# A change to a kernel

A Trainium2 kernel in raw Bass. Each change is traced through the code before it is run; then its result is given, and at the end why.

## The inputs

From the reference program:

~~~python
D_MODEL = 2048
BATCH = 1
SEQ = 256
DEPTH = 2
CHUNK = 64
N_EVEN = (DEPTH + 1) // 2
N_ODD = DEPTH // 2
DN_ALPHA = (2 * DEPTH) ** 0.25
DN_BETA = (8 * DEPTH) ** -0.25
LN_EPS = 1e-5
A_WIDTH = D_MODEL // 2
A_HEAD = 64
A_HEADS = A_WIDTH // A_HEAD
A_DECAY_LORA = 64
A_ICL_LORA = 64
A_GATE_LORA = 160
A_SIZES = (A_WIDTH, A_WIDTH, A_WIDTH, A_DECAY_LORA, A_ICL_LORA, A_GATE_LORA)
A_COLS = sum(A_SIZES)
A_GN_EPS = 64e-5
B_WIDTH = D_MODEL // 2
B_BLOCKS = 16
B_BLOCK = B_WIDTH // B_BLOCKS
B_CONV = 4
B_C = 8.0
B_COLS = 2 * B_WIDTH
EVEN_COLS = A_COLS + B_COLS
C_HEADS = 16
C_HEAD_DIM = 128
C_Q_RANK = 512
C_KV_RANK = 256
IDX_HEADS = 16
IDX_DIM = 64
TOPK_MAX = 256
Q_BLOCK = 128
ODD_SIZES = (C_Q_RANK, C_KV_RANK, IDX_DIM, IDX_HEADS)
ODD_COLS = sum(ODD_SIZES)
REL_BUCKETS = 32
REL_MAX_DIST = 128
D_FF = 5632
FFN_CONV = 3
PLE_DIM = 256
HEAD_DIM = 128
BLOCK = 128
WINDOW = 128
RMS_EPS = 1e-6
NEG_INF = -1e30
SWA_HEADS = 8
SWA_KV_HEADS = 2
MLA_HEADS = 4
MLA_V_DIM = 128
def setup_inputs(seed=0):
    out = dict(first_inputs(seed))
    for name, value in second_inputs(seed + 1).items():
        if name != "x":
            out[name + "_2"] = value
    return out
def setup_inputs(seed=0):
    import zlib
    import numpy as np
    out = dict(_drawn_inputs(seed))
    spreads = {}
    factors = {'rel_bias': 3.522,
     'ffn_conv_b': 5.077,
     'a_w2': 8.0,
     'a_a0': 6.912,
     'a_k_k': 8.0,
     'a_k_a': 8.0,
     'a_gn_g': 8.0,
     'a_gn_b': 8.0,
     'b_conv_b': 3.688,
     'b_b_r': 8.0,
     'b_b_i': 8.0,
     'c_q_norm': 8.0,
     'c_kv_norm': 8.0,
     'c_kidx_g': 8.0,
     'c_kidx_b': 8.0,
     'norm_g_2': 4.74,
     'swa_sink_2': 8.0,
     'mla_q_norm_2': 8.0,
     'mla_kv_norm_2': 8.0,
     'diff_subln_2': 8.0,
     'final_norm_2': 2.863}
    for name, (base, spread) in spreads.items():
        noise = np.random.default_rng([zlib.crc32(name.encode()), seed]).standard_normal(out[name].shape)
        drawn = base * np.exp(spread * noise) if base else spread * noise
        out[name] = __import__('jax').numpy.asarray(drawn.astype(out[name].dtype))
    for name, factor in factors.items():
        out[name] = (out[name] * factor).astype(out[name].dtype)
    return out
~~~

## The kernel

This version passes the check below. Parts that the changes do not touch are left out, as marked.

~~~python
from contextlib import ExitStack
import numpy as np
import concourse.bass as bass
from concourse import mybir
T = 256
P = 128
D = 2048
DT = D // P
DFF = 5632
FT = DFF // P
DEPTH = 2
ALPHA = float((2 * DEPTH) ** 0.25)
# ... lines 13 to 16 left out
R3 = 3
MB = 5
FC = 11
HHW = FT * T
SCR = 2 * (HHW + FC * 2 * P) - 2 * T
# ... lines 22 to 53 left out
UNITS = {"ea": (9, 1), "eb": (2, 1), "ec": (11, 1), "ev_out": (8, 1), "up0": (FT, 1), "down0": (8, 4), "pp0": (8, 0), "pg0": (8, 1),
# ... lines 55 to 58 left out
SPLIT = ["ea", "eb", "ec", "ev_out", "up0", "down0", "pg0", "od_in", "od_out", "up1", "down1", "pg1",
         "in20", "ib0", "out20", "in21", "ib1", "out21"]
WIDE = ["ea", "eb", "ec", "up0", "down0", "pg0", "od_in", "od_out", "up1", "down1", "pg1",
        "in20", "ib0", "out20", "in21", "ib1", "out21"]
# ... lines 63 to 65 left out
    for name, first, n in (("ea", 0, 9), ("eb", 9, 2), ("ec", 11, 11)):
# ... lines 67 to 78 left out
def mixer_jobs():
    order = []
    def add(name, n=1):
# ... lines 82 to 87 stand in the diff
    add("la", 4)
    add("ks")
# ... lines 90 to 92 left out
    for tt in range(2):
# ... lines 94 to 121 left out
    for key, n in (("sa2", 2), ("gnx0", 4), ("s2", 1), ("z2", 1), ("y2", 1), ("x3", 2), ("sa3", 2), ("z3", 1), ("y3", 1)):
# ... lines 123 to 129 left out
    for key in ("dq", "dkm", "dkv", "wt", "dc", "ct"):
# ... lines 131 to 160 left out
def build(nc, dram, out):
    F = mybir.dt.float32
# ... lines 163 to 166 left out
    JOB = mixer_jobs()
    PIECE0, UNIT0, STEP0 = {}, {}, {}
    piece_done = []
    HALF0 = {}
    g = u = s = halves = 0
    for name, n, _ in WEIGHTS:
        PIECE0[name], UNIT0[name], STEP0[name] = g, u, s
        if name in UNITS:
            units, per = UNITS[name]
            steps = 2 * n if name in SPLIT else max(n, units)
            if name in SPLIT:
                HALF0[name] = halves
                piece_done += [("w_lo", halves + 2 * (k + 1)) for k in range(n)]
                halves += 2 * n
# ... lines 181 to 187 stand in the diff
            piece_done.append(("mb_done", JOB[last] + 1))
        g += n
# ... lines 190 to 192 left out
    with ctx:
        def sb(name, words):
            return ctx.enter_context(nc.sbuf_tensor(name, [P, words], F))
# ... lines 196 to 209 left out
        FR = mybir.dt.float32r
        arena = nc.sbuf_base + (-nc.sbuf_base) % 32
        sb("arena", 2 * DT * T + SCR + 2 * T)
        X = DT * T
# ... lines 214 to 220 left out
        all_r = named("all_r", 0, 2 * X + SCR, FR)
        scrv = scr_r[:, :].rearrange("p (a t) -> p a t", t=T)
        allv = all_r[:, :].rearrange("p (a t) -> p a t", t=T)
        xav = xa[:, :].rearrange("p (a t) -> p a t", t=T)
        xbv = xb[:, :].rearrange("p (a t) -> p a t", t=T)
        bank = [ctx.enter_context(nc.psum_tensor(f"bank{i}", [P, 512], F)) for i in range(R3 + MB)]
        def tiles(at, n, t=T):
            return scr[:, at:at + n * t].rearrange("p (a t) -> p a t", t=t)
        def v(name, i=0, n=1):
            return vec[:, VCOL[name] + i:VCOL[name] + i + n]
        def m(name, w=128, at=0):
            return mat[:, MCOL[name] + at:MCOL[name] + at + w]
# ... lines 233 to 236 left out
        names = ["g_done", "mb_done", "in_vec", "in_mat", "in_x", "first_hi", "first_lo", "in_p", "in_bias", "bias_out", "out_done",
# ... lines 238 to 241 left out
                 "elem", "kb_tok", "tm", "mn", "nfin", "xq", "yq", "sq",
                 "gn_c", "gn_s", "gn_e", "gn_q", "gn_r", "zv_gate", "gate_g", "in_lg", "yb_hi", "yb_lo", "yb_done",
# ... lines 244 to 250 stand in the diff
        w_ready = [ctx.enter_context(nc.semaphore(f"w_ready{i}")) for i in range(R3)]
        bank_free = [ctx.enter_context(nc.semaphore(f"bank_free{i}")) for i in range(R3)]
# ... lines 253 to 256 left out
        def wt(g, kt, cols):
            return slot_of(g)[:, 0:kt * cols].rearrange("p (k n) -> p k n", n=cols)
        def unit_bank(u):
            return bank[u % R3]
        def job_bank(j):
            return bank[R3 + j % MB]
        def job_free(j):
            return mb_free[j % MB]
        def freed(j):
            return j // MB + 2
# ... lines 267 to 280 left out
        def steps_of(name):
            return 8 if name[:4] == "down" else 2
# ... lines 283 to 354 left out
        SV, RV = xtra[:, 4 * T:5 * T], xtra[:, 5 * T:6 * T]
# ... lines 356 to 361 left out
        WHI, WLO = ([spl_r[:, 4096 * h + o:4096 * h + o + 2048].rearrange("p (k n) -> p k n", n=P)
                     for h in range(2)] for o in (0, 2048))
        DHI, DLO = ([dsp_r[:, FC * P * (2 * h + o):FC * P * (2 * h + o + 1)].rearrange("p (k n) -> p k n", n=P)
# ... lines 365 to 370 left out
            return (tile + 22 if tile < 10 else tile - 10) if tile < 32 else tile
        def low_part(c):
# ... lines 373 to 378 stand in the diff
        def halves_of(name):
            return (DHI, DLO, FC) if name[:4] == "down" else (WHI, WLO, DT)
# ... lines 381 to 391 left out
        RHS = {name: (SOURCE[name], rtiles(all_r, hi), rtiles(all_r, lo)) for name, (hi, lo) in HI_LO.items()
               if name in SOURCE}
        RHS.update({"ev_out": (YT, rtiles(scr_r, 4864), rtiles(scr_r, 0)),
                    "pg0": (xav, rtiles(scr_r, 5632), rtiles(scr_r, 9728)),
                    "od_out": (QQ, rtiles(scr_r, 6144), rtiles(scr_r, 10240)),
                    "pg1": (xbv, rtiles(scr_r, 5632), rtiles(scr_r, 9728))})
        for l in range(2):
            RHS[f"out2{l}"] = (Y2, rtiles(scr_r, 0), rtiles(scr_r, 7680))
        FOLLOWS = {"pg0": ("od_in", None), "pg1": ("in20", 0), "out20": ("in21", 1), "out21": (None, 2)}
        def pair(name, kk):
            if name[:4] == "down":
                a, b = kk, FT + low_slot(kk)
                return scrv[:, a:b + 1:b - a, :]
            a, b = sorted(at_ // T + kk for at_ in HI_LO[name])
            if name not in SOURCE:
                a, b = a - 2 * X // T, b - 2 * X // T
                return scrv[:, a:b + 1:b - a, :]
            return allv[:, a:b + 1:b - a, :]
# ... lines 410 to 414 left out
        LN_NEXT = ("up0", "pg0", "up1", "pg1")
        def free_of(name, k):
            u = UNIT0[name] + k
            return bank_free[u % R3], 2 * (u // R3) + 4
        def freed_unit(name, k, half, i):
            u = wide_unit(name, k, half)
# ... lines 421 to 426 stand in the diff
            return UNIT0[name] + 2 * k + half
        def sums(b, name):
            low = low_side(name)
            return b[:, (1 - low) * T:(2 - low) * T], b[:, low * T:(low + 1) * T]
        SU = sumbuf[:, :].rearrange("p (b x t) -> p b x t", b=R3, x=2)
        @block.sync
        def _(sp):
            def first_quarters():
                for q in range(4):
                    part = slice(4 * T * q, 4 * T * (q + 1))
                    sp.dma_start(xa[:, part], dram["x"][:, part]).then_inc(x_part[q], 16)
                    sp.dma_start(slot_of(0)[:, part], dram["ea"][0][:, part])\
                        .then_inc(w_part[q] if q < 3 else w_ready[0], 16)
# ... lines 440 to 519 left out
                sp.dma_start(out[:, cols], xb[:, cols]).then_inc(S["out_done"], 16)
            sp.wait_ge(S["out_done"], 64)
# ... lines 522 to 528 stand in the diff
                def unit(k, i):
                    u = u0 + k
# ... lines 531 to 536 stand in the diff
                        for kk in tile_order:
                            mm(out_, WHI[half][:, kk, :], rlo[:, kk, :], start=False, stop=False)
                        pe.wait_ge(S["w_lo"], at(HALF0[name] + half + 1, k, i, 2))
                        for kk in range(DT):
                            one = mm(out_, WLO[half][:, kk, :], rhi[:, kk, :], start=False, stop=kk == DT - 1)
                        one.then_inc(S["g_done"], 1)
                if after:
                    for k in range(k0, UNITS[name][0]):
                        if name == "ev_out":
                            unit(k, 0)
                        elif k == 0 and name[:2] == "pg":
# ... lines 548 to 553 stand in the diff
                    for k in range(k0, UNITS[name][0]):
                        unit(k, 0)
                else:
                    rounds(pe, n_units or UNITS[name][0], unit)
            def moments(n, k):
# ... lines 559 to 562 left out
                for x in range(2):
                    one = mm(b[:, 0:T], m("ones"), SQB[:, k % 3, x * T:(x + 1) * T], start=k + x == 0,
                             stop=k + x == 8, skip_group_check=True)
                if k < 7:
                    one.then_inc(S["h_used"], 1)
                else:
                    done(one)
            def wide_half(name, k, half, i, first=False, count=1):
                _, rhi, rlo = RHS[name]
                u = wide_unit(name, k, half)
                b = unit_bank(u)
                main, low = sums(b, name)
                pe.wait_ge(bank_free[u % R3], i * 4 + (2 * (u // R3) + 2))
                pe.wait_ge(S["w_hi"], at(HALF0[name] + half + 1, k, i, 2))
                early = 12 if name[:4] == "out2" else DT
                def from_high(first_, last):
                    for kk in range(first_, last):
                        if kk % 4 == 0:
                            pe.wait_ge(S["r_hi"], 4 * R_SPLIT.index(name) + kk // 4 + 1)
                        mm(main, WHI[half][:, kk, :], rhi[:, kk, :], start=kk == 0, stop=False,
                           skip_group_check=True)
                def from_low(first_, last):
                    for kk in range(first_, last):
                        if kk % 4 == 0:
                            pe.wait_ge(S["r_lo"], 4 * R_SPLIT.index(name) + kk // 4 + 1)
                        last_ = mm(low, WHI[half][:, kk, :], rlo[:, kk, :], start=False, stop=False,
                                   skip_group_check=True)
                    return last_
                if first:
                    from_high(0, early)
                    from_low(0, early)
                    if early < DT:
                        from_high(early, DT)
                else:
                    for kk in range(DT):
                        mm(b[:, :], WHI[half][:, kk, :], pair(name, kk), start=kk == 0, stop=False,
                           skip_group_check=True)
                pe.wait_ge(S["w_lo"], at(HALF0[name] + half + 1, k, i, 2))
                for kk in range(DT):
                    one = mm(main, WLO[half][:, kk, :], rhi[:, kk, :], start=False, stop=kk == DT - 1,
                             skip_group_check=True)
                if first and early < DT:
                    one = from_low(early, DT)
                one.then_inc(S["g_done"], count)
# ... lines 607 to 647 stand in the diff
                both_halves(name, [b[0] for b in both], [b[1] for b in both], units)
            def wide(name, n_pieces=None, k0=0):
# ... lines 650 to 656 left out
                last = n_pieces or UNITS[name][0]
                if k0:
                    for k in range(k0 + 1, last):
# ... lines 660 to 666 stand in the diff
                        pe.wait_ge(S["hh_hi"], 6 * l + H_SPLIT[piece])
                        for half in range(2):
                            u = wide_unit(name, k, half)
                            b = unit_bank(u)
                            main, _ = sums(b, name)
# ... lines 672 to 677 stand in the diff
                                   start=piece + kk == 0, stop=False, skip_group_check=True)
                            pe.wait_ge(S["w_lo"], ready)
                            for kk in range(FC):
                                one = mm(main, DLO[half][:, kk, :], HHI[:, piece * FC + kk, :], start=False,
                                         stop=piece == 3 and kk == FC - 1, skip_group_check=True)
                            one.then_inc(S["g_done"], 1)
# ... lines 684 to 686 left out
            def resident(name, k, u, pairs, stepper):
                pe.wait_ge(bank_free[u % R3], 2 * (u // R3) + 2)
# ... lines 689 to 692 left out
                one.then_inc(S["g_done"], 1)
            def arrived(name, k=0):
                g = PIECE0[name] + k
                pe.wait_ge(w_ready[g % R3], 16 * (g // R3 + 1))
            def open_job(key):
                j = JOB[key]
                pe.wait_ge(job_free(j), j // MB + 1)
                return job_bank(j)
# ... lines 701 to 704 left out
            def done(one):
                one.then_inc(S["mb_done"], 1)
            def evacuated(key):
# ... lines 708 to 738 stand in the diff
                def embedded(k):
                    resident(f"pp{l}", 0, UNIT0[f"pp{l}"] + k,
                             [(h, [(w[:, kk, (2 * k + h) * P:(2 * k + h + 1) * P], PIN[:, kk, :]) for kk in range(2)])
                              for h in range(2)], None)
                def after(k):
                    if k == 7:
                        pe.wait_ge(S["in_p"], 16 * (l + 1))
# ... lines 746 to 752 stand in the diff
            def first_piece():
                _, rhi, _ = RHS["ea"]
                n = R_SPLIT.index("ea")
                banks = [unit_bank(wide_unit("ea", 0, half)) for half in range(2)]
                for half in range(2):
                    u = wide_unit("ea", 0, half)
                    pe.wait_ge(bank_free[u % R3], 2 * (u // R3) + 2)
                for q in range(4):
                    pe.wait_ge(S["r_hi"], 4 * n + q + 1)
                    pe.wait_ge(S["r_lo"], 4 * n + q + 1)
# ... lines 763 to 886 left out
                    pe.wait_ge(S["w_hi"], count + tile)
# ... lines 888 to 892 left out
                    pe.wait_ge(S["w_lo"], count + tile)
# ... lines 894 to 1072 left out
            def ev_after(k):
                norm_sums(0, "ev_out", xav, xbv, k)
# ... lines 1075 to 1081 stand in the diff
                if p == 3:
                    b = open_job(("bv", 0))
# ... lines 1084 to 1150 left out
            for t in range(16 + 4):
# ... lines 1152 to 1180 left out
                if 0 <= t - 4 < 16:
                    h = t - 4
                    if h == 0:
                        arrived("uv")
# ... lines 1185 to 1191 stand in the diff
                wide_half(f"in2{l}", 0, 0, 0, True)
                moments(l, 7)
# ... lines 1194 to 1297 left out
        def _(act):
# ... lines 1299 to 1302 left out
            def rhs(name, first=0, last=4):
                src, hi, _ = RHS[name]
                for part in parts_of(name)[first:last]:
                    if name[:4] == "out2":
                        act.wait_ge(S["g2_act"], 16 * int(name[4]) + 4 * part + 4)
                    sl = slice(4 * part, 4 * part + 4)
                    A(hi[:, sl, :], src[:, sl, :], ACT.Copy).then_inc(S["r_hi"], 1)
            def fresh(name, k):
# ... lines 1311 to 1323 left out
                if n is not None:
                    if k >= 3:
                        act.wait_ge(S["h_used"], 7 * n + k - 2)
                    A(SQB[:, k % 3, :], src[:, 2 * k:2 * k + 2, :].rearrange("p a t -> p (a t)"), ACT.Square,
                      scale=float(D ** -0.5)).then_inc(S["h_sq"], 1)
            def split(name, k, i, per=1, which=(0, 1), count=1, steps=None):
                g = PIECE0[name] + k
                high, _, kt = halves_of(name)
                def value(first):
                    return first + 2 * k if isinstance(i, int) else i * (2 * R3 * per) + (first + 2 * k)
                act.wait_ge(w_ready[g % R3], i * (16 * per) + 16 * (g // R3 + 1))
                w = wt(g, kt, 2 * P)
                for half in which:
                    if k or not isinstance(i, int):
                        act.wait_ge(S["g_done"], steps or value(STEP0[name] - 1 + half))
                    elif HALF0[name]:
                        last = SPLIT[SPLIT.index(name) - 1]
                        mixed = halves_of(last)[2] != kt
# ... lines 1342 to 1347 stand in the diff
            def high_in_place(l, c):
                act.wait_ge(S["hh_lo"], 6 * l + c + 1)
                A(hidden_part(HHI, c), hidden_part(HH, c), ACT.Copy).then_inc(S["hh_hi"], 1)
            def down(l):
                name = f"down{l}"
                for piece, parts in enumerate(((2,), (3, 4), (5,), ())):
                    split(name, piece, 0, 4, (1,))
                    for c in parts:
                        rounded(l, c)
                    if piece < 3:
                        split(name, piece + 1, 0, 4, (0,))
                    for c in parts:
                        high_in_place(l, c)
# ... lines 1361 to 1388 left out
            def job_wait(key):
                j = JOB[key]
                act.wait_ge(S["mb_done"], j + 1)
                return job_bank(j)
            def normed(name, n, x, res):
# ... lines 1394 to 1403 left out
                def square(first, last):
                    A(x[:, first:last, :], res[:, first:last, :], ACT.Square).then_inc(S["ln_sq"], 1)
                def embedded(k):
                    u = UNIT0[f"pp{l}"] + k
                    act.wait_ge(S["g_done"], STEP0[f"pp{l}"] + k + 1)
# ... lines 1409 to 1420 stand in the diff
                    if k < 7:
                        ahead(k, 0)
# ... lines 1423 to 1426 left out
                    if k >= 6:
                        act.wait_ge(*evicted(name, n, k - 1))
                        square(2 * k - 2, 2 * k)
# ... lines 1430 to 1454 stand in the diff
                def head(k, half, i):
                    if half == 0:
                        act.wait_ge(S["up_h"], at(l * FT + 1, k, i, 1))
                    lows(name, k, half, i, SU[:, k % R3, half, :])
                def unit(k, i):
                    for half in range(2):
                        col = 2 * FT * l + FT * half
                        summed(name, k, half, i)
                        one = A(GU[:, k % R3, half, :], SU[:, k % R3, half, :], ACT.Identity,
                                bias=pick(v("cb", col, FT), index(k, i)), scale=pick(v("cw2", col, FT), index(k, i)))
# ... lines 1465 to 1894 left out
        def _(ve):
            V = nc.vector
            chain = [0]
            def link(ins):
                chain[0] += 1
                ins.then_inc(S["dve"], 1)
                ve.wait_ge(S["dve"], chain[0])
            def linked(ins, sem, value):
                ins.then_inc(sem, 1)
                ve.wait_ge(sem, value)
            def tt(out, a, b, op):
                return V.tensor_tensor(out, a, b, op)
            def ts(out, a, s1, s2=None, op0=ALU.mult, op1=ALU.bypass):
                return V.tensor_scalar(out, a, s1, s2, op0, op1) if s2 is not None else V.tensor_scalar(out, a, s1, None, op0)
            def stt(out, a, s, b, op0=ALU.mult, op1=ALU.add):
                return V.scalar_tensor_tensor(out=out, in0=a, scalar=s, in1=b, op0=op0, op1=op1)
            def unit_wait(name, k, i):
                ve.wait_ge(S["g_done"], at(STEP0[name] + steps_of(name), k, i, steps_of(name)))
            def rhs(name, first=0, last=4):
                src, hi, lo = RHS[name]
                n = R_SPLIT.index(name)
                for j, part in list(enumerate(parts_of(name)))[first:last]:
                    sl = slice(4 * part, 4 * part + 4)
                    ve.wait_ge(S["r_hi"], 4 * n + j + 1)
                    tt(lo[:, sl, :], src[:, sl, :], hi[:, sl, :].bitcast(F), ALU.subtract).then_inc(S["r_lo"], 1)
# ... lines 1920 to 1951 left out
            def split(name, k, i, per=1, which=(0, 1), count=1):
                g = PIECE0[name] + k
# ... lines 1954 to 1963 stand in the diff
                        split(name, k0 + k + 1, i)
                    unit(k0 + k, i)
# ... lines 1966 to 1970 left out
            def add_low(name, k, half, i, dst):
                u = wide_unit(name, k, half)
                ve.wait_ge(S["low_act"], at(LOW0[name] + half + 1, k, i, 2))
                tt(dst, sums(unit_bank(u), name)[0], dst, ALU.add).then_inc(bank_free[u % R3], 2)
            def summed(name, k, half, i):
                ve.wait_ge(*freed_unit(name, k, half, i))
            def add_both(name, k, half, dst, x, scale, sem):
# ... lines 1978 to 1999 left out
            def job_wait(key):
                j = JOB[key]
                ve.wait_ge(S["mb_done"], j + 1)
                return job_bank(j)
# ... lines 2004 to 2037 left out
                    stt(Z[:, tile, 1:T], SE[:, p % 3, 0:T - 1], v("mu", tile), Z[:, tile, 1:T]).then_inc(S["z_dve"], 1)
# ... lines 2039 to 2202 left out
                    ve.wait_ge(S["w_hi"], HALF0["ev_out"] + 2 * unit + tile + 1)
# ... lines 2204 to 2323 left out
            def normed(name, n, x, res):
# ... lines 2325 to 2341 left out
                def evict(k):
# ... lines 2343 to 2346 left out
                    if name != "ev_out":
                        for half in range(2):
                            if down_ and k < 7:
# ... lines 2350 to 2355 stand in the diff
                    if k > 4:
                        tt(res[:, pair_, :], x[:, pair_, :], made, ALU.add).then_inc(bank_free[u % R3], 2)
                    else:
                        stt(res[:, pair_, :], x[:, pair_, :], ALPHA, made).then_inc(bank_free[u % R3], 2)
                def add_squares(first, n_tiles):
                    return tt(x[:, 0:n_tiles, :], x[:, 0:n_tiles, :], x[:, first:first + n_tiles, :], ALU.add)
                for k in range(8):
                    if k < 7:
                        if not down_:
# ... lines 2365 to 2374 stand in the diff
                        one = tt(x[:, 0:2, :], (res if k == 1 else x)[:, 0:2, :], res[:, 2 * k:2 * k + 2, :], ALU.add)
                        if k < 3:
# ... lines 2377 to 2379 left out
                    if k == 4:
# ... lines 2381 to 2383 left out
                        ve.wait_ge(*evicted(name, n, 4))
                        for first, last in ((0, 4), (4, 8), (8, 10)):
# ... lines 2386 to 2405 stand in the diff
                    sl = slice(first, last)
                    link(tt(res[:, sl, :], res[:, sl, :], repeat(SV, last - first), ALU.subtract))
# ... lines 2408 to 2425 stand in the diff
                def head(k, half, i):
                    add_low(name, k, half, i, SU[:, k % R3, half, :])
# ... lines 2428 to 2630 left out
                def scaled(name, k, half, dst):
                    ve.wait_ge(*freed_unit(name, k, half, 0))
                    tt(dst, dst, RX, ALU.mult).then_inc(S["scaled"], 1)
# ... lines 2634 to 2810 left out
    first = np.concatenate([ev[:, 0:b0], np.repeat(zero, 96, 1)], 1)
# ... lines 2812 to 2828 left out
    d["ev_out"] = _tiled(a["ev_w_out"][0], 16, 256)
    for l in range(2):
        up = a["ffn_w_up"][l].reshape(D, 2, FT, P).transpose(0, 2, 1, 3).reshape(D, 2 * DFF)
# ... lines 2832 to 2837 left out
        part = [w[:, o[i]:o[i + 1]] for i in range(12)]
# ... lines 2839 to 2853 left out
    d["od_out"] = _tiled(a["od_w_out"][0], 16, 256)
# ... lines 2855 to 2858 left out
    part = {
        "ln1_g": _cols(a["ln1_g"]), "ln1_b": _cols(a["ln1_b"]), "ln2_g": _cols(a["ln2_g"]), "ln2_b": _cols(a["ln2_b"]),
        "cw0": _cols(cw[:, 0]), "cw1": _cols(cw[:, 1]), "cw2": _cols(cw[:, 2]), "cb": _cols(a["ffn_conv_b"]),
        "mu": _cols(_pad(a["a_mu"][0], 27 * P)), "w0": _cols(a["a_w0"]), "a0": _cols(a["a_a0"]),
        "kk": _cols(a["a_k_k"]), "ka": _cols(a["a_k_a"]), "rk": _cols(a["a_r_k"]), "gng": _cols(a["a_gn_g"]),
        "gnb": _cols(a["a_gn_b"]), "bw0": _cols(bw[0]), "bw1": _cols(bw[1]), "bw2": _cols(bw[2]), "bw3": _cols(bw[3]),
# ... lines 2865 to 2893 left out
~~~

## The check

Each version is built for the chip and then run in the instruction-level simulator with its race detector on. The run must end, and the outputs must be finite and agree with the reference within bounds. A version can fail by a data race, a semaphore race, a deadlock, NaN or inf, wrong values, a read of memory that it has not written, or a refusal by the build. The simulator fills memory that was never written with NaN and refuses most reads of bytes that still belong to an earlier tile.

## Change 1, to the kernel above

~~~diff
--- before.py
+++ after.py
@@ -82,6 +82,7 @@
         order.extend((name, i) for i in range(n))
     def norm(name):
         add(name + "_mean")
+        add(name + "_mu")
         add(name + "_var")
     add("bd", 8)
     add("lw", 4)
@@ -181,7 +182,7 @@
             else:
                 piece_done += [("g_done", s + (k + 1) * steps // n) for k in range(n)]
             s += steps
-            u += 2 * units if name in WIDE else units
+            u += 2 * units if name in WIDE else units + (name == "ev_out")
         else:
             last = {"bd": ("bd", 7), "lwa": ("la", 3), "uv": ("V", 15), "muq0": ("mq0", 2), "mukv0": ("mv0", 1),
                     "muq1": ("mq1", 2), "mukv1": ("mv1", 1)}[name]
@@ -244,7 +245,7 @@
                  "c_sq", "c_e", "c_q", "c_n", "k_c", "k_s", "k_e", "k_q", "k_n", "relu", "bv_w",
                  "at_max", "at_exp", "at_p", "ol",
                  "h_sq", "h_used", "x_gain", "scaled", "h_var", "h_std", "h_ready", "g2_act", "m_sq", "m_e", "m_q", "m_n",
-                 "ln_y", "x_act", "low_act", "g2_sig", "w_hi", "w_lo", "r_hi", "r_lo", "hh_r", "hh_lo", "hh_hi", "kk_n", "k_a", "kk_r", "rope_r", "sincos", "rope_done", "t_max", "t_exp", "t_p", "d_sq", "d_q", "dl_e", "dl_s"]
+                 "ln_y", "x_act", "x_two", "low_act", "g2_sig", "w_hi", "w_lo", "r_hi", "r_lo", "hh_r", "hh_lo", "hh_hi", "kk_n", "k_a", "kk_r", "rope_r", "sincos", "rope_done", "t_max", "t_exp", "t_p", "d_sq", "d_q", "dl_e", "dl_s"]
         S = {n: ctx.enter_context(nc.semaphore(n)) for n in names}
         x_part = [ctx.enter_context(nc.semaphore(f"x_part{i}")) for i in range(4)]
         w_part = [ctx.enter_context(nc.semaphore(f"w_part{i}")) for i in range(3)]
@@ -373,6 +374,12 @@
             return HLO[:, low_slot(HCUT[c]):low_slot(HCUT[c]) + HCUT[c + 1] - HCUT[c], :]
         def hidden_part(tensor, c):
             return tensor[:, HCUT[c]:HCUT[c + 1], :]
+        FIRST_SECOND_HALF = {"up0": (8960, 16896), "up1": (0, 16896)}
+        def first_weights(name, half):
+            if name not in FIRST_SECOND_HALF or not half:
+                return WHI[half], WLO[half]
+            return [all_r[:, 2 * X + o:2 * X + o + 2048].rearrange("p (k n) -> p k n", n=P)
+                    for o in FIRST_SECOND_HALF[name]]
         R_SPLIT = [name for name in SPLIT if name[:4] != "down" and name[:2] not in ("ib", "eb", "ec")]
         def parts_of(name):
             return (2, 3, 0, 1) if name == "ev_out" else (0, 1, 2, 3)
@@ -421,6 +428,10 @@
             return bank_free[u % R3], i * 4 + (2 * (u // R3) + 4)
         def evicted(name, n, k):
             return free_of(name, k) if name == "ev_out" else (S["ln_res"], 16 * (n - 1) + 2 * k + 2)
+        def evicted_tile(name, n, tile):
+            if name != "ev_out":
+                return S["ln_res"], 16 * (n - 1) + tile + 1
+            return free_of(name, tile - 7)
         def low_side(name):
             return 0 if name in HI_LO and HI_LO[name][1] < HI_LO[name][0] else 1
         def wide_unit(name, k, half):
@@ -522,7 +533,7 @@
         @block.tensor
         def _(pe):
             mm = nc.tensor.matmul
-            def product(name, n_units=None, k0=0, after=None):
+            def product(name, n_units=None, k0=0, after=None, last_half=None):
                 u0, n = UNIT0[name], R_SPLIT.index(name)
                 _, rhi, rlo = RHS[name]
                 tile_order = [4 * part + j for part in parts_of(name) for j in range(4)]
@@ -531,6 +542,11 @@
                     pe.wait_ge(bank_free[u % R3], i * 2 + (2 * (u // R3) + 2))
                     for half in range(2):
                         out_ = unit_bank(u)[:, half * T:(half + 1) * T]
+                        if last_half and k + half == 8:
+                            last_half()
+                            u += 1
+                            out_ = unit_bank(u)[:, 0:T]
+                            pe.wait_ge(bank_free[u % R3], 2 * (u // R3) + 2)
                         pe.wait_ge(S["w_hi"], at(HALF0[name] + half + 1, k, i, 2))
                         for kk in tile_order:
                             mm(out_, WHI[half][:, kk, :], rhi[:, kk, :], start=kk == tile_order[0], stop=False)
@@ -548,6 +564,8 @@
                             first_unit(name)
                         else:
                             for half in range(2):
+                                if last_half and k + half == 8:
+                                    last_half()
                                 wide_half(name, k, half, 0, k + half == 0)
                         after(k)
                 elif k0:
@@ -607,41 +625,49 @@
             def both_halves(name, high, low, units):
                 n, first = R_SPLIT.index(name), HALF0[name]
                 _, rhi, rlo = RHS[name]
+                whi, wlo = zip(*(first_weights(name, half) for half in range(2)))
                 for u in units:
                     pe.wait_ge(bank_free[u % R3], 2 * (u // R3) + 2)
                 pe.wait_ge(S["w_hi"], first + 2)
-                pe.wait_ge(S["w_lo"], first + 2)
+                pe.wait_ge(S["w_lo"], first + (2 if name in FIRST_SECOND_HALF else 1))
+                def tiles_of(part):
+                    return range(4 * part, 4 * part + 4)
+                def high_high(half, part):
+                    pe.wait_ge(S["r_hi"], 4 * n + part + 1)
+                    for kk in tiles_of(part):
+                        mm(high[half], whi[half][:, kk, :], rhi[:, kk, :], start=kk == 0, stop=False, skip_group_check=True)
+                def low_high(half, part):
+                    if half and not part:
+                        pe.wait_ge(S["w_lo"], first + 2)
+                    for kk in tiles_of(part):
+                        mm(high[half], wlo[half][:, kk, :], rhi[:, kk, :], start=False, stop=kk == DT - 1,
+                           skip_group_check=True)
+                def high_low(half, part):
+                    pe.wait_ge(S["r_lo"], 4 * n + part + 1)
+                    for kk in tiles_of(part):
+                        one = mm(low[half], whi[half][:, kk, :], rlo[:, kk, :], start=False, stop=kk == DT - 1,
+                                 skip_group_check=True)
+                    return one
                 def from_high(part):
-                    pe.wait_ge(S["r_hi"], 4 * n + part + 1)
                     for half in range(2):
-                        for w in (WHI[half], WLO[half]):
-                            for kk in range(4 * part, 4 * part + 4):
-                                mm(high[half], w[:, kk, :], rhi[:, kk, :], start=kk == 0 and w is WHI[half],
-                                   stop=half == 1 and kk == DT - 1 and w is WLO[half], skip_group_check=True)
-                def from_low(part):
-                    pe.wait_ge(S["r_lo"], 4 * n + part + 1)
+                        high_high(half, part)
                     for half in range(2):
-                        for kk in range(4 * part, 4 * part + 4):
-                            one = mm(low[half], WHI[half][:, kk, :], rlo[:, kk, :], start=False,
-                                     stop=half == 0 and kk == DT - 1, skip_group_check=True)
-                        if part == 3:
-                            one.then_inc(S["g_done"], 1)
+                        low_high(half, part)
                 from_high(0)
-                if name[:2] == "up":
-                    from_low(0)
-                    from_high(1)
-                    from_low(1)
-                    from_high(2)
-                    from_low(2)
-                    from_high(3)
-                else:
-                    from_high(1)
-                    from_low(0)
-                    from_high(2)
-                    from_low(1)
-                    from_high(3)
-                    from_low(2)
-                from_low(3)
+                for half in range(2):
+                    high_low(half, 0)
+                from_high(1)
+                for half in range(2):
+                    high_low(half, 1)
+                from_high(2)
+                high_high(0, 3)
+                low_high(0, 3)
+                high_low(0, 2)
+                high_low(0, 3).then_inc(S["g_done"], 1)
+                high_high(1, 3)
+                low_high(1, 3)
+                high_low(1, 2)
+                high_low(1, 3).then_inc(S["g_done"], 1)
             def first_unit(name):
                 units = [wide_unit(name, 0, half) for half in range(2)]
                 both = [sums(unit_bank(u), name) for u in units]
@@ -660,7 +686,7 @@
                         unit(k, 0)
                 else:
                     rounds(pe, last - 1, lambda k, i: unit(k + 1, i))
-            def down(name, after):
+            def down(name, after, last_half):
                 l = int(name[4])
                 def unit(k):
                     for piece in range(4):
@@ -672,6 +698,8 @@
                             if piece == 0:
                                 pe.wait_ge(bank_free[u % R3], 2 * (u // R3) + 2)
                             ready = HALF0[name] + 8 * k + 2 * piece + half + 1
+                            if k + piece + half == 11:
+                                last_half()
                             pe.wait_ge(S["w_hi"], ready)
                             for kk in range(FC):
                                 mm(b[:, :], DHI[half][:, kk, :], pair(name, piece * FC + kk),
@@ -708,31 +736,37 @@
                 j = JOB[key]
                 pe.wait_ge(job_free(j), freed(j))
             def norm_sums(n, name, x, res, k):
-                mean, var = (f"ln{n}_mean", 0), (f"ln{n}_var", 0)
+                mean, mu, var = [(f"ln{n}_{job}", 0) for job in ("mean", "mu", "var")]
                 if k == 4:
                     b = open_job(mean)
                     pe.wait_ge(S["ln_sum"], n + 1)
                     done(acc(b[:, 0:T], [(m("ones"), x[:, i, :]) for i in range(2)]))
                 if k == 6:
-                    b = open_job(var)
+                    b = open_job(mu)
                     pe.wait_ge(S["ln_cent"], 3 * n + 3)
                     pe.wait_ge(*evicted(name, n, 5))
                     for i in range(8, 12):
-                        mm(b[:, T:2 * T], m("ones"), res[:, i, :], start=i == 8, stop=False, skip_group_check=True)
+                        mm(b[:, 0:T], m("ones"), res[:, i, :], start=i == 8, stop=False, skip_group_check=True)
                 if k == 7:
                     b = job_bank(JOB[var])
-                    pe.wait_ge(S["ln_add"], n + 1)
-                    for i in range(2):
-                        mm(b[:, 0:T], m("ones"), x[:, i, :], start=False, stop=False, skip_group_check=True)
-                    pe.wait_ge(*evicted(name, n, 6))
-                    for i in range(12, 16):
-                        if i == 14:
-                            pe.wait_ge(*evicted(name, n, 7))
-                        mm(b[:, T:2 * T], m("ones"), res[:, i, :], start=False, stop=i == 15, skip_group_check=True)
-                    pe.wait_ge(S["ln_sq"], 6 * n + 6)
                     for i in range(14, 16):
+                        pe.wait_ge(*evicted_tile(name, n, i))
+                        one = mm(job_bank(JOB[mu])[:, 0:T], m("ones"), res[:, i, :], start=False, stop=i == 15,
+                                 skip_group_check=True)
+                        if i == 15:
+                            done(one)
+                        pe.wait_ge(S["ln_sq"], 7 * n + i - 8)
                         one = mm(b[:, 0:T], m("ones"), x[:, i, :], start=False, stop=i == 15, skip_group_check=True)
                     done(one)
+            def earlier_sums(n, name, x, res):
+                b = job_bank(JOB[(f"ln{n}_mu", 0)])
+                pe.wait_ge(*evicted(name, n, 6))
+                for i in range(12, 14):
+                    mm(b[:, 0:T], m("ones"), res[:, i, :], start=False, stop=False, skip_group_check=True)
+                b = open_job((f"ln{n}_var", 0))
+                pe.wait_ge(S["ln_add"], n + 1)
+                for i in range(2):
+                    mm(b[:, 0:T], m("ones"), x[:, i, :], start=i == 0, stop=False, skip_group_check=True)
             def ffn(l, x, res):
                 wide(f"up{l}")
                 w = wt(PIECE0[f"pp{l}"], 2, D)
@@ -746,7 +780,7 @@
                         arrived(f"pp{l}")
                         embedded(0)
                     norm_sums(2 * l + 1, f"down{l}", x, res, k)
-                down(f"down{l}", after)
+                down(f"down{l}", after, lambda: earlier_sums(2 * l + 1, f"down{l}", x, res))
                 for k in range(1, 8):
                     embedded(k)
                 product(f"pg{l}", after=lambda k: moments(0, k - 1) if l else None)
@@ -1075,7 +1109,7 @@
             for unit in range(2):
                 first_half(unit)
                 ev_after(unit)
-            product("ev_out", k0=2, after=ev_after)
+            product("ev_out", k0=2, after=ev_after, last_half=lambda: earlier_sums(0, "ev_out", xav, xbv))
             ffn(0, xav, xbv)
             for p in range(8):
                 wide_half("od_in", p // 2, p % 2, 0, p == 0)
@@ -1185,7 +1219,8 @@
                     evacuated(("O", h))
                     b = open_job(("V", h))
                     done(acc(b[:, 0:T], [(w[:, 2 * h + r, :], OL[:, h % 2, r, :]) for r in range(2)]))
-            product("od_out", after=lambda k: norm_sums(2, "od_out", xbv, xav, k))
+            product("od_out", after=lambda k: norm_sums(2, "od_out", xbv, xav, k),
+                    last_half=lambda: earlier_sums(2, "od_out", xbv, xav))
             ffn(1, xbv, xav)
             for l in range(2):
                 name = f"ib{l}"
@@ -1342,6 +1377,10 @@
                         act.wait_ge(S["g_done"], STEP0[last] + HALF0[name] - HALF0[last] - (0 if mixed else 1 - half))
                         act.wait_ge(S["w_lo"], HALF0[name] - (0 if mixed else 1 - half))
                     A(high[half], w[:, :, half * P:(half + 1) * P], ACT.Copy).then_inc(S["w_hi"], count)
+            def split_ahead(name):
+                g = PIECE0[name]
+                act.wait_ge(w_ready[g % R3], 16 * (g // R3 + 1))
+                A(first_weights(name, 1)[0], wt(g, DT, 2 * P)[:, :, P:2 * P], ACT.Copy).then_inc(S["w_hi"], 1)
             def rounded(l, c):
                 act.wait_ge(S["up_h"], FT * l + HCUT[c + 1] + R3)
                 A(low_part(c), hidden_part(HH, c), ACT.Copy).then_inc(S["hh_r"], 1)
@@ -1409,12 +1448,14 @@
                     A(PP[:, 2 * k:2 * k + 2, :], unit_bank(u)[:, :].rearrange("p (a t) -> p a t", a=2), ACT.Copy)\
                         .then_inc(bank_free[u % R3], 2)
                 def high(part):
-                    for i in range(4 * part, 4 * part + 4):
+                    for i in range(4 * part, min(4 * part + 4, 14)):
                         if i % 4 == 0 or i == 2:
                             act.wait_ge(S["ln_y"], 5 * n + (i // 2 + 1 if i < 4 else part + 2))
                         A(x[:, i, :], x[:, i, :], ACT.Identity, bias=v(bias, DT * l + i), scale=v(gain, DT * l + i))\
                             .then_inc(S["x_act"], 1)
-                    act.wait_ge(S["x_act"], 16 * n + 4 * part + 4)
+                    act.wait_ge(S["x_act"], 14 * n + min(4 * part + 4, 14))
+                    if part == 3:
+                        act.wait_ge(S["x_two"], 2 * n + 2)
                     sl = slice(4 * part, 4 * part + 4)
                     A(RHS[nxt][1][:, sl, :], x[:, sl, :], ACT.Copy).then_inc(S["r_hi"], 1)
                 for k in range(8):
@@ -1430,25 +1471,24 @@
                     if k < 7:
                         ahead(k, 1)
                     elif not down_:
+                        split_ahead(nxt)
                         split(nxt, 0, 0, 1, (0,))
+                for tile in range(14, 16):
+                    act.wait_ge(*evicted_tile(name, n, tile))
+                    square(tile, tile + 1)
                 if down_:
-                    split(nxt, 0, 0, 1, (0,))
-                else:
-                    split(nxt, 0, 0, 1, (1,))
-                act.wait_ge(*evicted(name, n, 7))
-                square(14, 16)
-                if down_:
-                    split(nxt, 0, 0, 1, (1,))
+                    split(nxt, 0, 0)
                     embedded(0)
+                    embedded(1)
                 act.wait_ge(S["ln_var"], n + 1)
                 A(RV, RV, ACT.Sqrt, bias=v("eps")).then_inc(S["ln_std"], 1)
                 if down_:
-                    for k in range(1, 4):
-                        embedded(k)
+                    embedded(2)
+                    embedded(3)
                 for part in range(4):
                     high(part)
                     if down_:
-                        for k in ((4,), (5, 6), (7,), ())[part]:
+                        for k in ((4, 5, 6), (7,), (), ())[part]:
                             embedded(k)
             def ffn(l, x):
                 name = f"up{l}"
@@ -1954,10 +1994,14 @@
                 high, low, kt = halves_of(name)
                 w = wt(g, kt, 2 * P)
                 for half in which:
-                    first = HALF0[name] + half + 1 + 2 * k
+                    first = HALF0[name] + half + 1 + 2 * k + (k == 0 and name in FIRST_SECOND_HALF)
                     ve.wait_ge(S["w_hi"], first if isinstance(i, int) else i * (2 * R3 * per) + first)
                     tt(low[half], w[:, :, half * P:(half + 1) * P], high[half].bitcast(F), ALU.subtract)\
                         .then_inc(S["w_lo"], count)
+            def split_ahead(name):
+                high, low = first_weights(name, 1)
+                ve.wait_ge(S["w_hi"], HALF0[name] + 1)
+                tt(low, wt(PIECE0[name], DT, 2 * P)[:, :, P:2 * P], high.bitcast(F), ALU.subtract).then_inc(S["w_lo"], 1)
             def walk(name, n, unit, k0=0):
                 def body(k, i):
                     if not (isinstance(i, int) and k0 + k + 1 >= UNITS[name][0]):
@@ -2350,6 +2394,16 @@
                                 split(name, 4 * (k + 1), 0, 4, (half,))
                             tile = 2 * k + half
                             add_both(name, k, half, res[:, tile, :], x[:, tile, :], None if k > 4 else ALPHA, S["ln_res"])
+                            if tile == 14 and not down_:
+                                split(nxt, 0, 0, 1, (0,))
+                        return
+                    if k == 7:
+                        for half in range(2):
+                            tile, u = 2 * k + half, UNIT0[name] + k + half
+                            ve.wait_ge(S["g_done"], STEP0[name] + 2 * k + half + 1)
+                            tt(res[:, tile, :], x[:, tile, :], unit_bank(u)[:, 0:T], ALU.add).then_inc(bank_free[u % R3], 2)
+                            if half == 0:
+                                split(nxt, 0, 0, 1, (0,))
                         return
                     unit_wait(name, k, 0)
                     made = unit_bank(u)[:, :].rearrange("p (a t) -> p a t", a=2)
@@ -2365,10 +2419,10 @@
                             ahead(k, 0)
                     else:
                         link(add_squares(2, 2))
-                        ve.wait_ge(S["ln_sq"], 6 * n + 5)
+                        ve.wait_ge(S["ln_sq"], 7 * n + 5)
                         linked(add_squares(12, 2), S["ln_add"], n + 1)
                         if not down_:
-                            split(nxt, 0, 0, 1, (0,))
+                            split_ahead(nxt)
                     evict(k)
                     if 1 <= k <= 3:
                         ve.wait_ge(*evicted(name, n, k))
@@ -2386,20 +2440,21 @@
                             tt(res[:, first:last, :], res[:, first:last, :], repeat(SV, last - first), ALU.subtract)\
                                 .then_inc(S["ln_cent"], 1)
                     if k == 5:
-                        ve.wait_ge(S["ln_sq"], 6 * n + 2)
+                        ve.wait_ge(S["ln_sq"], 7 * n + 2)
                         link(add_squares(4, 4))
                     if k == 6:
-                        ve.wait_ge(S["ln_sq"], 6 * n + 4)
+                        ve.wait_ge(S["ln_sq"], 7 * n + 4)
                         link(add_squares(8, 4))
                     if k < 7:
                         ahead(k, 1)
                 if down_:
                     split(nxt, 0, 0, 1, (0,))
-                split(nxt, 0, 0, 1, (1,))
+                key = (f"ln{n}_mu", 0)
+                b = job_wait(key)
+                linked(ts(SV, b[:, 0:T], 1.0 / D), job_free(JOB[key]), freed(JOB[key]))
+                link(stt(RV, SV, -1.0, SV, ALU.mult, ALU.mult))
                 key = (f"ln{n}_var", 0)
                 b = job_wait(key)
-                link(ts(SV, b[:, T:2 * T], 1.0 / D))
-                link(stt(RV, SV, -1.0, SV, ALU.mult, ALU.mult))
                 linked(stt(RV, b[:, 0:T], 1.0 / D, RV, ALU.mult, ALU.add), S["ln_var"], n + 1)
                 ve.engine_nop().then_inc(job_free(JOB[key]), 1)
                 def cent(first, last):
@@ -2408,18 +2463,27 @@
                 def scaled(first, last):
                     sl = slice(first, last)
                     tt(x[:, sl, :], res[:, sl, :], repeat(RV, last - first), ALU.mult).then_inc(S["ln_y"], 1)
-                cent(0, 2)
+                gain, bias = (("ln1_g", "ln1_b"), ("ln2_g", "ln2_b"))[n % 2]
+                cent(0, 4)
                 ve.wait_ge(S["ln_std"], n + 1)
                 link(V.reciprocal(RV, RV))
                 scaled(0, 2)
-                cent(2, 4)
                 scaled(2, 4)
-                for part in range(1, 4):
-                    cent(4 * part, 4 * part + 4)
-                    scaled(4 * part, 4 * part + 4)
-                    if part > 1 or not down_:
-                        rhs(nxt, part - 1 - down_, part - down_)
-                rhs(nxt, 3 - down_, 4)
+                cent(4, 8)
+                scaled(4, 8)
+                if down_:
+                    split(nxt, 0, 0, 1, (1,))
+                rhs(nxt, 0, 1)
+                cent(8, 12)
+                scaled(8, 12)
+                rhs(nxt, 1, 2)
+                cent(12, 16)
+                scaled(12, 16)
+                ve.wait_ge(S["ln_y"], 5 * n + 5)
+                for i in range(14, 16):
+                    ts(x[:, i, :], x[:, i, :], v(gain, DT * (n // 2) + i), v(bias, DT * (n // 2) + i), ALU.mult, ALU.add)\
+                        .then_inc(S["x_two"], 1)
+                rhs(nxt, 2, 4)
                 ve.engine_nop().then_inc(S["x_ready"], 1)
             def ffn(l, x, res):
                 name = f"up{l}"
~~~

### Trace

**1. The hunks, in order.**
- `mixer_jobs`: adds job `_mu` between `_mean` and `_var`, shifting later job numbers.
- Unit count: `ev_out` gets nine bank units instead of eight.
- Names: semaphore `x_two`.
- `first_weights`: half 1 of the first `up` piece goes to scr words 8960 or 0 (high) and 16896 (low).
- `evicted_tile`: a per-tile wait on `ln_res`, or on `bank_free` for `ev_out`.
- PE `product`, `down`: call `last_half` before the very last half; `ev_out` puts that half in bank unit 8.
- PE `both_halves`: new order, half 0 finishing early.
- PE `norm_sums`, `earlier_sums`: separate mu and var banks.
- ACT: `split_ahead`, squares 14 and 15 apart, 14 `x_act` per norm, moved `embedded`.
- DVE: `split` threshold, `split_ahead`, per-tile eviction at k=7, mu and var handling, new tail with `x_two`.

**2. Bank units of `ev_out`.** `k + half == 8` is met only at k=7, half 1. Half 0 writes unit 7; then `u += 1` writes `unit_bank(u)[:, 0:T]` of unit 8, after its `bank_free` wait (unit 5's release). DVE reads `unit_bank(u)[:, 0:T]` with u = UNIT0+7+half, after `g_done` STEP0+15 and STEP0+16, each releasing 2. `free_of(name, tile - 7)` gives units 7 and 8 for tiles 14 and 15. `up0` starts at unit 9, whose bank follows unit 6. Every unit is taken and released once, and DVE's read of tile 14 is in another bank than PE's half 1.

**3. Job banks.** Are jobs finished in number order? Mean at k=4; mu opens at k=6, var opens in `earlier_sums`, then k=7 calls `done` for mu at i=15 and for var after the loop. This is mean, mu, var, so `mb_done >= j + 1` holds its meaning. Consecutive jobs lie in different banks of five. Mu starts with `start=i == 8`, var with `start=i == 0`. The Trainium skill says a first matmul clears bits for its whole bank and quadrants; no second start falls in either bank. DVE releases mu with the `ts` and var with the `engine_nop`. Other callers of `norm`, if any, are left out.

**4. Deadlock around `last_half`.** PE stops before the last half on `ln_add >= n + 1`. DVE makes that at the top of k=7, before `evict(7)`, after `ln_sq >= 7n + 5`. ACT's fifth square is (12,14) at its k=7, after `evicted(k - 1)`, tile 13. Neither needs unit 7's half 1 in the printed lines. For `down`, `k + piece + half == 11` is only 7, 3, 1. Four ACT lines before the square are left out. Printed threshold 2 needs tiles 4 to 8, threshold 4 needs 8 to 12, threshold 5 needs 12 to 14, so squares for tiles below 10 belong before them; no printed line makes ACT wait there for the last half. The cycle is not shown.

**5. Square counts.** Five squares before the tail, then `square(tile, tile + 1)` twice: seven per norm. PE waits `7n + i - 8`, which is 7n+6 and 7n+7. DVE waits 7n+2, 7n+4, 7n+5. All multipliers are 7.

**6. Split order for `up`.** ACT `split_ahead` raises `w_hi` to HALF0+1; half 0 raises it to HALF0+2 after `g_done` reaches 15 of the previous 16. DVE's `split_ahead` waits HALF0+1; its `split` for half 0 computes HALF0+0+1+0+1 = HALF0+2. Could the extra 1 fall on a later piece? `walk_wide` passes `k0 + k + 1`, at least 1, so `k == 0` is false there. DVE waits for half 0 inside `evict(7)` after tile 14; ACT reaches that split on PE's half 0 alone. Beside the waits of `last_half` (step 4) and for its bank, PE's half 1 then needs `ev_out`/`od_out` weights already split at k=6. No wait closes a cycle.

`value(STEP0 - 1 + half)` for k=1 gives STEP0+1 for half 0: PE's increment after `high_low(0, 3)` follows every use of WHI[0] and WLO[0]. Half 1 waits STEP0+2.

**7. Bytes of the early weights.** `ev_out` operands occupy 0–4096 and 4864–8960; up0's high weights occupy 8960–11008, adjacent only. `od_out` operands occupy 6144–14336; up1's high weights occupy 0–2048. Both low weights occupy 16896–18944, within scr's 27648. For up1 the words also belong to hidden tiles 0–7. Tile 0 is made from both halves of unit 0, whose second `g_done` follows `high_low(1, 3)`, the last use of these weights; tiles 35–43 come far later. Where `up`'s own operands and other scratch lie is left out.

**8. `both_halves`.** Each half has its own unit and bank. `high_high(half, 0)` starts the bank; the low columns then overwrite under cleared bits and accumulate later. Half 0 and half 1 both cover parts 0 to 3 of all three products: part 3 and the low part 2 are issued once per half at the end. For `pg`, `low_high(1, 0)` waits first+2; DVE's later `split` of half 1 waits only on ACT's two splits, which precede `embedded`. That closes without PE.

**9. `embedded` order.** ACT does squares, splits, then `embedded(0)` and `embedded(1)`. PE's `embedded(1)` follows `norm_sums` at k=7, which needs the squares just made. `embedded(7)` on PE needs ACT to free unit 4, done after `high(0)`, which needs DVE's `ln_y` only.

**10. Tail of the norm.** `scaled` is called five times: `ln_y` still 5 per norm. ACT makes tiles 0–13, `x_act` 14n+14. DVE waits `5 * n + 5`, then writes tiles 14 and 15; ACT's copy of part 3 waits `x_two` 2n+2; DVE's `rhs(nxt, 2, 4)` waits `r_hi`. Gain index `n % 2`, layer `n // 2` match norms 0 to 3. Two fp32 pointer scalars share a dtype, as the Trainium skill requires. PE's reads of `res[14]`, `res[15]` end before mu's `done`, so `cent` is ordered after these reads; SV and RV steps are linked.

**11. Forecast.** No printed line yields a fault. The riskiest access is `split_ahead` into scr while the previous product still runs; the ranges in step 7, and the `evicted(name, n, 6)` that ACT passes first, close it as far as printed. Residual doubt lies in omitted scratch placements and omitted ACT lines. A pass is expected.

Verdict before the run: it passes the check (chance of passing: 77 in 100).

### Result

The version passed the check. It also gave the right result on a Trainium2 chip.

## Why change 1 passed

A near version failed with a data race:

~~~text
PsumBankConflict: PSUM bank conflict (core 0): DVE READ(bank0) and the earlier PE WRITE(bank0) both use PSUM bank 0, partitions 0-31, and nothing orders them: the earlier instruction is PE instruction #3943 and engine DVE is only synchronized with PE instructions through #3918.
Prior Instruction I-5215 :  PE Matmult out=[dt.float32@bank0_set+256:[[512, 128], [1, 256]]] in=[dt.float32r@scr_r_54_set+3072:[[22528, 128], [1, 256]], dt.float32r@spl_r_55_set+5632:[[8192, 128], [1, 128]]] start_tensor_calc=False stop_tensor_calc=False tile_size=(128, 128) tile_position=(0, 0) 
[cut]
~~~

From that version to this one (the hunks that bear on the fault; 11 others are left out):

~~~diff
--- before.py
+++ after.py
@@ -182,5 +183,5 @@
                 piece_done += [("g_done", s + (k + 1) * steps // n) for k in range(n)]
             s += steps
-            u += 2 * units if name in WIDE else units
+            u += 2 * units if name in WIDE else units + (name == "ev_out")
         else:
             last = {"bd": ("bd", 7), "lwa": ("la", 3), "uv": ("V", 15), "muq0": ("mq0", 2), "mukv0": ("mv0", 1),
@@ -431,6 +432,5 @@
             if name != "ev_out":
                 return S["ln_res"], 16 * (n - 1) + tile + 1
-            sem, value = free_of(name, tile // 2)
-            return sem, value - 1 + tile % 2
+            return free_of(name, tile - 7)
         def low_side(name):
             return 0 if name in HI_LO and HI_LO[name][1] < HI_LO[name][0] else 1
@@ -545,4 +545,7 @@
                         if last_half and k + half == 8:
                             last_half()
+                            u += 1
+                            out_ = unit_bank(u)[:, 0:T]
+                            pe.wait_ge(bank_free[u % R3], 2 * (u // R3) + 2)
                         pe.wait_ge(S["w_hi"], at(HALF0[name] + half + 1, k, i, 2))
                         for kk in tile_order:
@@ -2402,10 +2399,8 @@
                         return
                     if k == 7:
-                        u = UNIT0[name] + k
                         for half in range(2):
-                            tile = 2 * k + half
+                            tile, u = 2 * k + half, UNIT0[name] + k + half
                             ve.wait_ge(S["g_done"], STEP0[name] + 2 * k + half + 1)
-                            tt(res[:, tile, :], x[:, tile, :], unit_bank(u)[:, half * T:(half + 1) * T], ALU.add)\
-                                .then_inc(bank_free[u % R3], 1)
+                            tt(res[:, tile, :], x[:, tile, :], unit_bank(u)[:, 0:T], ALU.add).then_inc(bank_free[u % R3], 2)
                             if half == 0:
                                 split(nxt, 0, 0, 1, (0,))
~~~

The place most easily broken is tile 14's early eviction in `ev_out`. DVE reads the last unit's half 0 after `g_done` STEP0+15 while PE is still multiplying half 1. The version separates them with `u += 1` and `out_ = unit_bank(u)[:, 0:T]`. Half 0 stays in unit 7 and half 1 goes to unit 8, whose bank differs modulo 3. The extra unit is counted by `+ (name == "ev_out")`, read by `u = ... UNIT0[name] + k + half`, and released by 2 each.

The near version kept both halves in one bank and read `unit_bank(u)[:, half * T:(half + 1) * T]`. Its message names a PE write at `bank0_set+256`, the second half's columns. The operands are `spl_r`+5632, which is WHI[1] tile 12 (4096 + 12·128), and `scr_r`+3072, tile 12 of `ev_out`'s low operand. DVE was synchronised only through #3918, before write #3943; likely its read is the tile 14 add.

The deciding rule comes from the message and the Trainium skill's PSUM page: two engines may not touch one bank and quadrant at once, even in disjoint columns. Disjoint columns therefore protected nothing. The near version on a chip: not run.

The trace in hindsight. The forecast was right. Step 2 decided it: "DVE's read of tile 14 is in another bank than PE's half 1". Step 11 names `split_ahead` as riskiest, whereas the run shows the shared bank to be the nearer danger.

Step 7's "tiles 35–43" is false: words 8960 to 11008 end at 43·256, so they are tiles 35 to 42. Step 8's "That closes without PE" is false: DVE's split stands behind `job_wait(key)` for mu and var, which PE increments; PE does so before `pg`, so no cycle arises.

Step 4 (ACT lines) and step 7 (where `up`'s own operands and other scratch lie) rested on left-out lines; the pass settles both doubts for the simulator, and the right chip result agrees.

To carry over. When a change lets Vector evict one half of a PSUM result before the matmuls of the other half finish, check that the halves lie in different banks, with unit counts, bank waits and release amounts changed together; disjoint columns of one bank do not suffice.
